# A change to a kernel

A Trainium2 kernel in raw Bass. Each change is traced through the code before it is run; then its result is given, and at the end why.

## The inputs

From the reference program:

~~~python
D_MODEL = 1024
BATCH = 1
SEQ = 1024
DEPTH = 2
DEC_BATCH = 8
DEC_SEQ = 16
PAST_LEN = 256
CHUNK = 64
N_A_LAYERS = DEPTH // 2
N_B_LAYERS = DEPTH - N_A_LAYERS
EPS = 1e-6
GLA_HEADS = 4
GLA_DK = D_MODEL // 2 // GLA_HEADS
GLA_DV = D_MODEL // GLA_HEADS
GLA_GATE_RANK = 16
GLA_TAU = 16.0
GLA_BLOCK = 64
GLA_IN = 2 * GLA_HEADS * GLA_DK + 2 * GLA_HEADS * GLA_DV + GLA_GATE_RANK
ATT_HEADS = 16
ATT_DH = D_MODEL // ATT_HEADS
N_PAST_CHUNKS = 8
BAND_PAST = N_PAST_CHUNKS * CHUNK
BAND = BAND_PAST + CHUNK
REL_CLIP = 128
NEG_INF = -1e30
D_FF = -(-8 * D_MODEL // (3 * 256)) * 256
kernel_name = "yoco_gla_chunkband_stream_step"
_drawn_inputs = setup_inputs
def setup_inputs(seed: int = 0) -> dict:
    key = jax.random.key(seed)
    ks = jax.random.split(key, 24)
    f32 = jnp.float32
    win = min(BAND_PAST, PAST_LEN)
    nrm = lambda k, shape, s: jax.random.normal(k, shape, f32) * s
    return {
        "x_prompt": nrm(ks[0], (BATCH, SEQ, D_MODEL), 1.0),
        "x_sample": nrm(ks[1], (DEC_BATCH, DEC_SEQ, D_MODEL), 1.0),
        "state_gla": nrm(ks[2], (N_A_LAYERS, DEC_BATCH, GLA_HEADS, GLA_DK, GLA_DV), 1.0),
        "cache_k": nrm(ks[3], (DEC_BATCH, win, ATT_HEADS, ATT_DH), 1.0),
        "cache_v": nrm(ks[4], (DEC_BATCH, win, ATT_HEADS, ATT_DH), 1.0),
        "norm_mix": 1.0 + nrm(ks[5], (DEPTH, D_MODEL), 0.02),
        "norm_ffn": 1.0 + nrm(ks[6], (DEPTH, D_MODEL), 0.02),
        "norm_final": 1.0 + nrm(ks[7], (D_MODEL,), 0.02),
        "gla_w_in": nrm(ks[8], (N_A_LAYERS, D_MODEL, GLA_IN), D_MODEL ** -0.5),
        "gla_w_gate2": nrm(ks[9], (N_A_LAYERS, GLA_GATE_RANK, GLA_HEADS * GLA_DK), GLA_GATE_RANK ** -0.5),
        "gla_b_gate": nrm(ks[10], (N_A_LAYERS, GLA_HEADS * GLA_DK), 0.1),
        "gla_norm": 1.0 + nrm(ks[11], (N_A_LAYERS, GLA_HEADS * GLA_DV), 0.02),
        "gla_w_out": nrm(ks[12], (N_A_LAYERS, GLA_HEADS * GLA_DV, D_MODEL), (GLA_HEADS * GLA_DV) ** -0.5),
        "kv_norm": 1.0 + nrm(ks[13], (D_MODEL,), 0.02),
        "w_kv": nrm(ks[14], (D_MODEL, 2 * ATT_HEADS * ATT_DH), D_MODEL ** -0.5),
        "attn_w_q": nrm(ks[15], (N_B_LAYERS, D_MODEL, ATT_HEADS * ATT_DH), D_MODEL ** -0.5),
        "attn_rel_bias": nrm(ks[16], (N_B_LAYERS, ATT_HEADS, 2 * REL_CLIP + 1), 0.5),
        "attn_w_out": nrm(ks[17], (N_B_LAYERS, ATT_HEADS * ATT_DH, D_MODEL), (ATT_HEADS * ATT_DH) ** -0.5),
        "ffn_w_gate": nrm(ks[18], (DEPTH, D_MODEL, D_FF), D_MODEL ** -0.5),
        "ffn_w_up": nrm(ks[19], (DEPTH, D_MODEL, D_FF), D_MODEL ** -0.5),
        "ffn_w_down": nrm(ks[20], (DEPTH, D_FF, D_MODEL), D_FF ** -0.5),
    }
def setup_inputs(seed=0):
    import zlib
    import numpy as np
    out = dict(_drawn_inputs(seed))
    spreads = {}
    factors = {'norm_ffn': 2.968, 'norm_final': 8.212, 'gla_norm': 4.575, 'kv_norm': 7.534}
    for name, (base, spread) in spreads.items():
        noise = np.random.default_rng([zlib.crc32(name.encode()), seed]).standard_normal(out[name].shape)
        drawn = base * np.exp(spread * noise) if base else spread * noise
        out[name] = __import__('jax').numpy.asarray(drawn.astype(out[name].dtype))
    for name, factor in factors.items():
        out[name] = (out[name] * factor).astype(out[name].dtype)
    return out
~~~

## The kernel

This version passes the check below. Parts that the changes do not touch are left out, as marked.

~~~python
from contextlib import ExitStack, contextmanager
import concourse.bass as bass
from concourse import mybir
F32 = mybir.dt.float32
F32R = mybir.dt.float32r
I32 = mybir.dt.int32
ALU = mybir.AluOpType
ACT = mybir.ActivationFunctionType
P = 128
D = 1024
DK = D // P
SEQ = 1024
DEC_B, DEC_S = 8, 16
DEC = DEC_B * DEC_S
TOK = SEQ + DEC
NT = TOK // P
GRP = 384
NG = TOK // GRP
EPS = 1e-6
GLA_H, GLA_DK, GLA_DV, GLA_BLOCK, GLA_TAU, RANK = 4, 128, 256, 64, 16.0, 16
STACK = 96
NQK, NV = GLA_H * GLA_DK, GLA_H * GLA_DV
# ... lines 23 to 33 left out
HALF = TOK // 2
GS, AHEAD = 3, 2
# ... lines 36 to 41 stand in the diff
    S.x_hi = ctx.enter_context(nc.sbuf_tensor(f"{tag}_x_hi", [P, DK, TOK], F32R))
    S.x_lo = ctx.enter_context(nc.sbuf_tensor(f"{tag}_x_lo", [P, DK, TOK], F32R))
def f32(ap):
    return ap.bitcast(F32)
@contextmanager
def semaphores(nc):
    made = []
    def sem(name):
        made.append(nc.alloc_semaphore(name))
        return made[-1]
# ... lines 52 to 54 left out
def product(pe, out, w_hi, w_lo, x_hi, x_lo, first, last):
    pe.matmul(out, w_hi, x_hi, start=first, stop=False)
    pe.matmul(out, w_lo, x_hi, start=False, stop=False)
    return pe.matmul(out, w_hi, x_lo, start=False, stop=last)
def begin(nc, S, a):
    with semaphores(nc) as sem:
        made, strip_in, strip_made, strip_kept = (
            sem(n) for n in ("consts_made", "strip_in", "strip_made", "strip_kept"))
        x_in = [sem(f"x_in{i}") for i in range(NT)]
        turned, taken = sem("x_turned"), sem("x_taken")
# ... lines 65 to 82 stand in the diff
            @block.sync
            def _(sp):
                for i in range(NT):
                    sp.dma_start(xt[:, i, :], rows[i]).then_inc(x_in[i], 16)
                    if i == 0:
                        sp.dma_start(S.gains[:, G_MIX0, :], a["norm_mix"][0].rearrange("(k p) -> p k", p=P),
                                     allow_slow_non_contiguous=True).then_inc(gain_in, 16)
# ... lines 90 to 97 stand in the diff
                pe.wait_ge(made, IDENT)
                for i in range(NT):
                    pe.wait_ge(x_in[i], 16)
                    if i >= 2:
                        pe.wait_ge(taken, i - 1)
# ... lines 103 to 123 stand in the diff
                    dve.wait_ge(turned, i + 1)
                    dve.tensor_copy(S.res[:, :, i * P:(i + 1) * P],
                                    ps[:, i % 2, :].rearrange("p (k t) -> p k t", t=P)).then_inc(taken, 1)
                    if i == 1:
                        dve.wait_ge(strip_in, 16)
# ... lines 129 to 134 stand in the diff
                def step(ins):
                    n[0] += 1
                    ins.then_inc(made, 1)
                    pool.wait_ge(made, n[0])
                step(pool.memset(S.ident[:], 0.0))
                step(pool.affine_select(S.ident[:], S.ident[:], [[-1, P]], ALU.not_equal, 1.0, base=0,
# ... lines 141 to 164 left out
                for x in (a_hi, a_lo):
                    pool.memset(x[:, :, 1::2].bitcast(F32), 0.0).then_inc(a_cleared, 1)
# ... lines 167 to 173 stand in the diff
        self.S, self.gain, self.sums, self.spread, self.final = S, gain, sums, spread, final
        self.squared, self.paired, self.added = sem(f"{tag}_squared"), sem(f"{tag}_paired"), sem(f"{tag}_added")
        self.summed, self.rooted, self.inverse = sem(f"{tag}_summed"), sem(f"{tag}_rooted"), sem(f"{tag}_inverse")
        self.diagonal, self.spread_out = sem(f"{tag}_diagonal"), sem(f"{tag}_spread")
        self.normed, self.rounded = sem(f"{tag}_normed"), sem(f"{tag}_rounded")
        self.low = [sem(f"{tag}_low{i}") for i in range(2)]
        self.work = ctx.enter_context(nc.sbuf_tensor(f"{tag}_work", [P, self.BUFS, GRP], F32))
        self.acc = ctx.enter_context(nc.sbuf_tensor(f"{tag}_acc", [P, NG, GRP], F32)) if acc is None else acc
        self.rms = ctx.enter_context(nc.sbuf_tensor(f"{tag}_rms", [P, NT], F32))
# ... lines 183 to 191 left out
    def squares(self, act):
        for q in range(NG * DK // 2):
            t, i = divmod(q, DK // 2)
            if q >= 2:
                act.wait_ge(self.added, q - 1)
            act.activation(self.work[:, q % 2 * 2:q % 2 * 2 + 2, :], self.S.res[:, 2 * i:2 * i + 2, t * GRP:(t + 1) * GRP],
                           ACT.Square).then_inc(self.squared, 1)
    def root(self, act):
        act.wait_ge(self.summed, NG)
        act.activation(self.rms[:], self.sums[:, :NT], ACT.Sqrt, bias=self.S.eps[:], scale=1.0 / D).then_inc(self.rooted, 1)
    def round(self, act):
        for c in range(NG * DK):
            act.wait_ge(self.normed, c + 1)
            act.copy(self.chunk(self.S.x_hi, c), self.work[:, c % self.BUFS, :]).then_inc(self.rounded, 1)
# ... lines 206 to 208 left out
    def sum_all(self, pe):
        for t in range(NG):
            pe.wait_ge(self.added, (t + 1) * DK // 2)
            for i in range(NG):
                tile = t * NG + i
                m = pe.matmul(self.sums[:, tile:tile + 1], self.acc[:, t, i * P:(i + 1) * P], self.S.ones[:, :1])
            m.then_inc(self.summed, 1)
    def spread_all(self, pe):
        for t in range(NG):
            pe.wait_ge(self.diagonal, t + 1)
            pe.matmul(self.spread[t], self.S.ones[:], self.acc[:, t, :]).then_inc(self.spread_out, 1)
# ... lines 220 to 222 left out
    def statistics(self, dve):
# ... lines 224 to 260 left out
    def split(self, engine, c):
        engine.wait_ge(self.rounded, c + 1)
        engine.tensor_tensor(self.chunk(self.S.x_lo, c), self.work[:, c % self.BUFS, :], f32(self.chunk(self.S.x_hi, c)),
                             ALU.subtract).then_inc(self.low[self.splitter(c)[0]], 1)
# ... lines 265 to 274 left out
class LateNorm(Norm):
    def __init__(self, nc, S, sem, ctx, tag, gain, sums, spread, acc=None):
        super().__init__(nc, S, sem, ctx, tag, gain, sums, [spread[t % len(spread)] for t in range(NG)], acc=acc)
        self.places = len(spread)
        self.kept = sem(f"{tag}_kept")
    def round(self, act, t):
        for c in range(t * DK, (t + 1) * DK):
            k = c % DK
            if self.gain is None:
                m = act.copy(self.chunk(self.S.x_hi, c), self.chunk(self.S.res, c))
            else:
                m = act.activation(self.chunk(self.S.x_hi, c), self.chunk(self.S.res, c), ACT.Copy,
                                   scale=self.S.gains[:, self.gain, k:k + 1])
            m.then_inc(self.rounded, 1)
# ... lines 289 to 291 left out
    def split(self, dve, t):
# ... lines 293 to 301 left out
    def keep(self, act):
        for t in range(NG):
            act.wait_ge(self.spread_out, t + 1)
            act.copy(self.work[:, t, :], self.spread[t]).then_inc(self.kept, 1)
    def spread_all(self, pe):
        for t in range(NG):
            pe.wait_ge(self.diagonal, t + 1)
            if t >= self.places:
                pe.wait_ge(self.kept, t - self.places + 1)
            pe.matmul(self.spread[t], self.S.ones[:], self.acc[:, t, :]).then_inc(self.spread_out, 1)
# ... lines 312 to 327 stand in the diff
            c = t * DK + DK - 1
            act.copy(self.chunk(self.S.x_hi, c), self.chunk(self.S.res, c)).then_inc(self.rounded, 1)
    def square_last(self, act, place):
        act.activation(place, self.S.res[:, DK - 1, :], ACT.Square).then_inc(self.squared, 1)
    def split(self, dve, t):
        for c in range(t * DK, (t + 1) * DK):
            if c % DK == DK - 1:
                dve.wait_ge(self.rounded, t + 1)
            x, hi, lo = (self.chunk(tensor, c) for tensor in (self.S.res, self.S.x_hi, self.S.x_lo))
            dve.tensor_tensor(lo, x, f32(hi), ALU.subtract).then_inc(self.low[0], 1)
# ... lines 338 to 341 left out
    def sum_all(self, pe):
        pe.wait_ge(self.added, 1)
        for tile in range(NT):
            t, i = divmod(tile, NG)
            m = pe.matmul(self.sums[:, tile:tile + 1], self.acc[:, t, i * P:(i + 1) * P], self.S.ones[:, :1])
        m.then_inc(self.summed, NG)
    def invert(self, dve):
# ... lines 349 to 369 left out
def fetch_out_operands(sp, dst, S, n):
    h, k, cols = O_PARTS[n]
    return sp.dma_start(dst[h][:, k, cols], S.o_rows.rearrange("(k p) t -> p k t", p=P)[
        :, k, h * HALF + cols.start:h * HALF + cols.stop])
def ffn(nc, S, tag, w_out, gain, w_gate, w_up, w_down, y_rows=None, first_weights=(), under_way=()):
    NB = 288
# ... lines 376 to 378 left out
    R, R_OUT = 9, 7
    LAST = FT - 1
    RUNS = [range(0, 4), range(4, 10), range(10, 16), range(16, 22)]
# ... lines 382 to 386 left out
    UNITS = [(c, m) for c in range(len(RUNS)) for m in range(DK)]
# ... lines 388 to 408 left out
    SEQ = [(i, n, b) for i in range(FT) for n, b in schedule(i)] + DOWN
# ... lines 410 to 416 left out
    MADE = ("u", "v", "c11", "w", "c22", "c12", "c21")
# ... lines 418 to 433 left out
    with semaphores(nc) as sem:
# ... lines 435 to 438 left out
        spilled = s("res_kept")
# ... lines 440 to 444 left out
        squared, gathered, summed, rooted, inverse = (s(n) for n in ("squared", "gathered", "summed", "rooted", "inverse"))
        last_squared, last_gathered = s("last_squared"), s("last_gathered")
        raw_in, down_in = some("raw_in"), some("down_in")
        first_sums, w_summed = s("first_sums"), s("w_summed")
# ... lines 449 to 463 left out
        with ExitStack() as ctx:
            x_sum = S.ahead
            x_lo = ctx.enter_context(nc.sbuf_tensor(f"{tag}_x_lo", [P, 2, 7, KH, NB], F32R))
            with nc.sbuf_tensor(f"{tag}_w_whole", [P, R_OUT, 512], F32) as w_sum:
                pass
            w_lo = ctx.enter_context(nc.sbuf_tensor(f"{tag}_w_lo", [P, R_OUT, 512], F32R))
            x_hi = ctx.enter_context(nc.sbuf_tensor(f"{tag}_x_hi", [P, 2, 7, KH, NB], F32R))
            w_hi = ctx.enter_context(nc.sbuf_tensor(f"{tag}_w_hi", [P, R_OUT, 512], F32R))
            y_rms = ctx.enter_context(nc.sbuf_tensor(f"{tag}_y_rms", [P, NT], F32))
            raw_0 = ctx.enter_context(nc.sbuf_tensor(f"{tag}_raw", [P, 2, D], F32))
            set_0 = ctx.enter_context(nc.sbuf_tensor(f"{tag}_set", [P, 5, NB], F32))
# ... lines 475 to 904 left out
                def square(h, m):
                    act.wait_ge(go_added, max(GO_DONE[h, m, g] for g in range(2)))
                    if m == 0 and h:
                        act.wait_ge(summed, 2)
                    elif m:
                        act.wait_ge(gathered, h * DK + m)
                    x = S.res[:, m, h * HT:(h + 1) * HT].rearrange("p (g t) -> p g t", g=2)
                    act.activation(squares if m else gather, x, ACT.Square).then_inc(squared, 1)
# ... lines 913 to 918 left out
                def root(t):
                    act.wait_ge(summed, t + 1)
                    act.activation(norm[t], norm[t], ACT.Sqrt, bias=S.eps[:], scale=1.0 / D).then_inc(rooted, 1)
# ... lines 922 to 1148 left out
                def invert(t):
                    dve.wait_ge(rooted, t + 1)
                    dve.reciprocal(norm[t], norm[t]).then_inc(inverse, 1)
# ... lines 1152 to 1273 left out
def mixer(nc, S, a, tag):
    H = GLA_H
    SAMPLE = NT - 1
    SLOTS = H * NT
    VW = GLA_DV
    VT = VW // P
    BLK = GLA_BLOCK
    NB = SEQ // BLK
    ST = 2
    STATES = 4
    HELD = 6
# ... lines 1285 to 1287 left out
    def items_of(s):
        h, i = at_slot(s)
        if h == H - 1:
            return [("g", h, i)]
# ... lines 1292 to 1307 stand in the diff
    def units_of(s):
        h, i = at_slot(s)
        if h + 1 == H:
            return []
        return {1: [("k", h + 1, 0)], 2: [("q", h + 1, 0)], 3: [("v", h + 1, c) for c in range(2)],
                SAMPLE: [("g", h + 1, c) for c in range(2)]}.get(i, [])
    def freed_by(x):
        kind, h, _ = x
# ... lines 1316 to 1341 left out
    FILL = {x: n for n, x in enumerate(FILLS)}
# ... lines 1343 to 1345 left out
    def outs_after(h, n):
        return h * NT + n // 2 + 1
# ... lines 1348 to 1354 stand in the diff
        done = {"a": s_("a_done"), "k": s_("kq_done"), "v": s_("v_done"), "g": s_("g_done")}
        done["q"] = done["k"]
        turn_filled = s_("turn_filled")
        taken = [s_(f"turn_taken{i}") for i in range(2)]
        softplus, decay, grown, scaled, lasts = (s_(n) for n in ("softplus", "decay", "grown", "scaled", "lasts"))
        prepared = s_("prepared")
        k2_made, spread_made, qz_made = s_("k2_made"), s_("spread_made"), s_("qz_made")
# ... lines 1362 to 1364 left out
        u_filled, stepped = s_("update_filled"), s_("stepped")
        o_filled, o_kept, squared = s_("out_filled"), s_("out_kept"), s_("squared")
        rooted, inverse, gated = s_("rooted"), s_("inverse"), s_("gated")
        m_ready = s_("mixed_ready")
        m_sent, st_in, st_out = S.mixed_sent, s_("state_in"), S.states_out
        with ExitStack() as ctx:
            def sb(name, shape, dt=F32):
# ... lines 1372 to 1380 stand in the diff
            o = flat[:, 4 * TOK:6 * TOK].rearrange("p (i d) -> p i d", d=VW)
            kq = flat[:, 6 * TOK:].rearrange("p (n t) -> p n t", t=TOK)
            acc = sb("squares", [P, NG, GRP])
            rank = sb("rank", [STACK, TOK], F32R)
            w2 = sb("w_gate2", [STACK, NQK], F32R)
# ... lines 1386 to 1400 left out
            sq = sb("square", [P, VW])
            ss, rms = sb("sums", [P, NT]), sb("rms", [P, NT])
# ... lines 1403 to 1414 stand in the diff
                     (G_FINAL, a["norm_final"]), (G_KV, a["kv_norm"]))
            def width(x):
                return VW if x[0] in "vg" else GRP
            def sums_bank(x):
                n = PLACE[x]
                place = (gps[:, 0], gps[:, 1], sps[:], ops[:], ups[:, 0], ups[:, 1])[n] if n < HELD else gps[:, n % 2]
# ... lines 1421 to 1425 left out
            def weights(x):
                kind, _, half = x
# ... lines 1428 to 1441 left out
            def _(sp):
                fetched = [MADE]
                def fetch(x):
                    kind, h, half = x
# ... lines 1446 to 1471 left out
                for x in UNITS[MADE:MADE + ST]:
                    fetch(x)
                sp.wait_ge(w2_cleared, 1)
                for n in range(3):
                    sp.dma_start(w2_raw[2 * n * RANK:(2 * n + 1) * RANK], a["gla_w_gate2"][0]).then_inc(w2_in, 16)
                sp.dma_start(bg[:], a["gla_b_gate"].rearrange("l (h p) -> p (l h)", p=P), allow_slow_non_contiguous=True
# ... lines 1478 to 1484 stand in the diff
                    sp.dma_start(S.gains[:, i, :], row.rearrange("(k p) -> p k", p=P),
                                 allow_slow_non_contiguous=True).then_inc(gains_in, 16)
# ... lines 1487 to 1507 left out
                sp.wait_ge(filled, len(ITEMS))
# ... lines 1509 to 1514 left out
                sp.dma_start(a["state_gla_prompt"][0, 0, H - 1, :, :], st_fin[:]).then_inc(st_out, 16)
                send_streams(H - 1, slice(0, DEC_B // 2))
# ... lines 1517 to 1523 stand in the diff
            def _(pool):
                def split_unit_(x):
                    u = UNIT[x]
                    hi, lo = weights(x)
                    pool.wait_ge(w_rounded, u - MADE + 1)
                    pool.tensor_tensor(lo, staged(x), f32(hi), ALU.subtract).then_inc(w_split, 1)
                def make_k2(n):
# ... lines 1531 to 1536 left out
                    blocks, length, first = block_tokens(i)
# ... lines 1538 to 1578 left out
            def _(pe):
                def piece(x, first, last_):
                    kind, h, t = x
                    n = PLACE[x]
# ... lines 1583 to 1589 stand in the diff
                            pe.wait_ge(done[ITEMS[old][0]], COUNT[ITEMS[old]])
                    dst = sums_bank(x)
                    for k in range(first, last_):
                        if kind in "vg":
                            cols, w = slice(t * P, (t + 1) * P), slice(k % 4 * VW, (k % 4 + 1) * VW)
                            m = product(pe, dst, S.x_hi[:, k, cols], S.x_lo[:, k, cols], wv_hi[:, k // 4, w],
                                        wv_lo[:, k // 4, w], k == 0, k == DK - 1)
                        else:
# ... lines 1598 to 1600 left out
                            cols, w = slice(t * GRP, (t + 1) * GRP), slice(k * wide, (k + 1) * wide)
# ... lines 1602 to 1611 left out
                def fill(x):
# ... lines 1613 to 1628 left out
                def scores(s):
# ... lines 1630 to 1638 left out
                    cols = slice(i * P, (i + 1) * P)
# ... lines 1640 to 1662 left out
                def out(s):
# ... lines 1664 to 1681 left out
                    else:
# ... lines 1683 to 1685 left out
                        for n in range(DEC_B):
                            r = slice(n // 2 * 2 * DEC_S, (n // 2 + 1) * 2 * DEC_S)
# ... lines 1688 to 1704 stand in the diff
                    run = items_of(s)
                    fills = fills_of(s)
# ... lines 1707 to 1725 left out
            def _(act):
                def round_weights(x):
                    u = UNIT[x]
                    if freed_by(x) is not None:
                        act.wait_ge(filled, freed_by(x) + 1)
                    act.wait_ge(loaded[u % ST], 16 * ((u - MADE) // ST + 1))
                    act.copy(weights(x)[0], staged(x)).then_inc(w_rounded, 1)
                def take_v(x):
                    _, h, i = x
                    act.wait_ge(filled, PLACE[x] + 1)
# ... lines 1736 to 1747 stand in the diff
                    act.wait_ge(o_kept, s + 1)
                    if i == 0 and h:
                        act.wait_ge(rooted, h)
                    if s:
                        act.wait_ge(squared, s)
                    act.activation(sq[:], o[:, i, :], ACT.Square, accum_out=ss[:, i:i + 1]).then_inc(squared, 1)
                def root(h, part):
                    act.wait_ge(squared, h * NT + part.stop)
                    if h:
                        act.wait_ge(gated, h * NT)
                    act.activation(rms[:, part], ss[:, part], ACT.Sqrt, bias=S.eps[:], scale=1.0 / VW).then_inc(rooted, 1)
                def take(x):
# ... lines 1760 to 1772 left out
                    else:
# ... lines 1774 to 1776 left out
                        for j in range(VT):
                            m = act.activation(mix[:, n % 3, j, :], src[:, j * P:(j + 1) * P], ACT.Copy,
                                               scale=ng[:, h * VT + j:h * VT + j + 1])
# ... lines 1780 to 1782 left out
                def decays(n):
                    is_taken(act, ("l", n))
                    act.activation(ln[:], ln[:], ACT.Exp, scale=-1.0).then_inc(softplus, 1)
                    act.wait_ge(softplus, 3 * n + 2)
                    act.activation(ln[:], ln[:], ACT.Ln, bias=1.0).then_inc(softplus, 1)
                def grow(n):
                    act.wait_ge(decay, 3 * n + 3)
                    if n:
                        act.wait_ge(done["q"], COUNT["q", (n - 1) // NG, (n - 1) % NG])
# ... lines 1792 to 1815 stand in the diff
                take(("k", 0))
                for s in range(SLOTS):
                    h, i = at_slot(s)
                    run, fills = items_of(s), fills_of(s)
                    if i == 0 and h:
                        root(h - 1, slice(0, NT))
# ... lines 1822 to 1846 left out
            def _(dve):
                def take_rank(t):
                    x = ("a", 0, t)
                    cols, high, low = slice(t * GRP, (t + 1) * GRP), slice(0, 4 * RANK), slice(4 * RANK, STACK)
# ... lines 1851 to 1861 left out
                def decays(n):
# ... lines 1863 to 1952 left out
                def gate_out(n):
                    h, i = at_slot(n)
                    last_head = h == H - 1
                    if i % NG == 0 if last_head else i == 0:
                        part = slice(i, i + NG if last_head else NT)
                        dve.wait_ge(rooted, norms_before(h, i))
                        dve.reciprocal(rms[:, part], rms[:, part]).then_inc(inverse, 1)
                        dve.wait_ge(inverse, norms_before(h, i))
                        dve.wait_ge(done["g"], COUNT["g", h, part.stop - 1])
                    if n >= 3:
# ... lines 1963 to 1969 stand in the diff
                dve.memset(reset[:, 0, ::BLK], 0.0).then_inc(prepared, 1)
# ... lines 1971 to 1990 stand in the diff
                    mask(s)
                    if i < SAMPLE:
# ... lines 1993 to 2013 left out
def attention(nc, S, a, tag):
# ... lines 2015 to 2017 left out
    SLOTS = PAIRS * TILES
# ... lines 2019 to 2024 left out
    VW = 2 * P
# ... lines 2026 to 2051 left out
    BEGIN = [(kind, 0, t) for kind in "kq" for t in range(NG)] + [("v", 0, i) for i in range(NT)]
# ... lines 2053 to 2066 left out
    EARLY = [("k", 0, 0), ("q", 0, 0), ("v", 0, 0), ("v", 0, 1)]
    SOON = [("k", 1, 0), ("q", 1, 0), ("v", 1, 0), ("v", 1, 1)]
    MADE = 2
    UNITS = EARLY + SOON + [x for s in range(SLOTS) for x in units_of(s)]
    UNIT = {x: n for n, x in enumerate(UNITS)}
    def freed_by(x):
        kind, n, _ = x
# ... lines 2074 to 2093 left out
    with semaphores(nc) as sem:
        spilled = sem("att_res_kept")
        loaded = [sem(f"att_w_loaded{i}") for i in range(ST)]
        w_scaled, w_rounded, w_split = sem("att_w_scaled"), sem("att_w_rounded"), sem("att_w_split")
        filled = sem("att_sums_filled")
# ... lines 2099 to 2103 left out
        exped, inverse, scaled = sem("att_exp"), sem("att_inverse"), sem("att_probs")
        turn_filled = sem("att_turn_filled")
        taken = [sem(f"att_turn_taken{i}") for i in range(2)]
# ... lines 2107 to 2110 left out
        with ExitStack() as ctx:
            def sb(name, shape, dt=F32):
                return ctx.enter_context(nc.sbuf_tensor(f"att_{name}", shape, dt))
            def pb(name, shape):
                return ctx.enter_context(nc.psum_tensor(f"att_{name}", shape, F32))
            sb("front", [P, (4 * DK * TOK * 2 + 4 * (2 * WIDE + 3 * 2 * D + 4 * WIDE)) // 4])
            S.x_hi, S.x_lo = S.att_x_hi, S.att_x_lo
            stage, w_hi, w_lo, probs, bias = S.att_stage, S.att_w_hi, S.att_w_lo, S.att_probs, S.att_bias
            wv_hi, wv_lo = sb("wv_hi", [P, 2, D], F32R), sb("wv_lo", [P, 2, D], F32R)
# ... lines 2120 to 2501 left out
                def round_weights(x):
                    u = UNIT[x]
                    hi, lo, slot = weights(x)
                    if freed_by(x) is not None:
                        act.wait_ge(filled, freed_by(x) + 1)
                    act.wait_ge(w_scaled, u - MADE + 1)
                    act.copy(hi[:, slot, :], stage[:, u % ST, :]).then_inc(w_rounded, 1)
                def take_v(x):
                    _, m, i = x
                    act.wait_ge(filled, PLACE[x] + 1)
                    if m >= 2 and i == 0:
                        act.wait_ge(v_sent[m % 2], m // 2 * 32)
                        act.wait_ge(turn_filled, FILL["o", ((m - 1) * 2 - 1) * TILES + SAMPLE, 1] + 1)
                    act.activation(v_rows[:, m % 2, i, :], sums_bank(PLACE[x], VW), ACT.Copy,
                                   scale=norm.rms[:, i:i + 1]).then_inc(v_done, 1)
# ... lines 2517 to 2611 left out
            def _(dve):
                def take_qk(x):
                    kind, p, t = x
                    cols = slice(t * GRP, (t + 1) * GRP)
# ... lines 2616 to 2679 left out
def build(nc, a):
    with ExitStack() as ctx:
        def sb(name, shape, dt=F32):
            return ctx.enter_context(nc.sbuf_tensor(name, shape, dt))
        def dram(name, shape):
            return nc.dram_tensor(name, shape, F32, kind="Internal").ap()
        S = Shared()
        with nc.sbuf_tensor("spare_below", [P, 2 * TOK], F32), nc.sbuf_tensor("spare", [P, 2, 2, 512], F32R) as S.spare:
            pass
        S.res = sb("res", [P, DK, TOK])
# ... lines 2690 to 2695 stand in the diff
            def first(name, shape, dt=F32):
                return front.enter_context(nc.sbuf_tensor(f"mix_{name}", shape, dt))
# ... lines 2698 to 2703 stand in the diff
            S.att_x_hi, S.att_x_lo = early("x_hi", [P, DK, TOK], F32R), early("x_lo", [P, DK, TOK], F32R)
            S.att_bias = early("bias", [P, 2, BAND_T * P])
            S.att_stage = early("w_stage", [P, 2, D])
            S.att_w_hi, S.att_w_lo = early("w_hi", [P, 2, D], F32R), early("w_lo", [P, 2, D], F32R)
            S.att_probs = early("probs", [P, 2, 2, BAND_T * P])
        S.o_rows = dram("o_rows", [D, TOK])
        S.res_rows = dram("res_rows", [P, DK, TOK])
        S.hid_rows = dram("hid_rows", [D_FF // P, P, TOK])
        S.strip_rows = dram("strip_rows", [HEADS, STRIP])
        S.strips = dram("strips", [HEADS, P, STRIP])
        S.caches_kept, S.strips_kept = nc.alloc_semaphore("caches_kept"), nc.alloc_semaphore("strips_kept")
# ... lines 2715 to 2720 stand in the diff
        ffn(nc, S, "f0", a["gla_w_out"][0], G_FFN0, a["ffn_w_gate"][0], a["ffn_w_up"][0], a["ffn_w_down"][0],
            first_weights=((a["w_kv"], G_KV), (a["attn_w_q"][0], G_MIX1)),
# ... lines 2723 to 2749 left out
~~~

## The check

Each version is built for the chip and then run in the instruction-level simulator with its race detector on. The run must end, and the outputs must be finite and agree with the reference within bounds. A version can fail by a data race, a semaphore race, a deadlock, NaN or inf, wrong values, a read of memory that it has not written, or a refusal by the build. The simulator fills memory that was never written with NaN and refuses most reads of bytes that still belong to an earlier tile.

## Change 1, to the kernel above

~~~diff
--- before.py
+++ after.py
@@ -36,6 +36,7 @@
 O_PARTS = [(h, slice(c * (DK // 2), (c + 1) * (DK // 2)), slice(g * (HALF // 2), (g + 1) * (HALF // 2)))
            for h in range(2) for g in range(2) for c in range(2)]
 G_MIX0, G_MIX1, G_FFN0, G_FFN1, G_FINAL, G_KV = range(6)
+RES_PAIRS = [slice(0, 2), slice(6, 8), slice(2, 4), slice(4, 6)]
 class Shared:
     pass
 def operands(nc, S, ctx, tag):
@@ -65,18 +66,24 @@
         gain_in, a_in = sem("first_gain_in"), sem("a_w_in")
         rounded, a_rounded, a_split = sem("x_rounded"), sem("a_w_rounded"), sem("a_w_split")
         a_cleared = sem("a_w_cleared")
+        wv_in = [sem(f"first_v_in{i}") for i in range(2)]
+        wv_rounded, wv_split = sem("first_v_rounded"), sem("first_v_split")
+        squared, lowered = sem("x_squared"), sem("x_lowered")
         with ExitStack() as ctx:
-            ctx.enter_context(nc.sbuf_tensor("begin_front", [P, 2 * DK * TOK + 6 * D], F32))
+            ctx.enter_context(nc.sbuf_tensor("begin_front", [P, 2 * DK * TOK + 10 * D], F32))
+            a_rows = ctx.enter_context(nc.sbuf_tensor("a_w_rows", [P, DK * RANK], F32))
+            squares = ctx.enter_context(nc.sbuf_tensor("x_squares", [P, D], F32))
             table = ctx.enter_context(nc.sbuf_tensor("bias_table", [HEADS, 2 * CLIP + 1], F32))
             strip = ctx.enter_context(nc.sbuf_tensor("bias_strip", [HEADS, STRIP], F32))
             xt = ctx.enter_context(nc.sbuf_tensor("x_rows", [P, NT, D], F32))
             ps = ctx.enter_context(nc.psum_tensor("x_ps", [P, 2, D], F32))
+            a_sums = ctx.enter_context(nc.psum_tensor("first_rank_ps", [P, 512], F32))
             block = ctx.enter_context(nc.Block())
             rows = [a["x_prompt"][0, i * P:(i + 1) * P, :] for i in range(NT - 1)]
             rows.append(a["x_sample"].rearrange("b s d -> (b s) d"))
             IDENT = 2
             w_in = a["gla_w_in"][0].rearrange("(k p) n -> p k n", p=P)
-            a_raw = S.mix_stage[:, 0, :DK * RANK]
+            a_raw = a_rows[:]
             a_hi, a_lo = (w[:, 0, :DK * STACK].rearrange("p (k c n) -> p k c n", k=DK, c=STACK // RANK)
                           for w in (S.mix_w_hi, S.mix_w_lo))
             a_thrice = a_raw.rearrange("p (k n) -> p k n", n=RANK).unsqueeze(2).to_broadcast([P, DK, 3, RANK])
@@ -90,8 +97,14 @@
                         sp.dma_start(table[:], a["attn_rel_bias"][0]).then_inc(strip_in, 16)
                     if i == 3:
                         sp.dma_start(a_raw.rearrange("p (k n) -> p k n", n=RANK), w_in[:, :, GLA_IN - RANK:]).then_inc(a_in, 16)
+                for half in range(2):
+                    sp.dma_start(S.mix_stage[:, half, :].rearrange("p (k n) -> p k n", n=GLA_DV),
+                                 w_in[:, 4 * half:4 * half + 4, 2 * NQK:2 * NQK + GLA_DV]).then_inc(wv_in[half], 16)
                 sp.wait_ge(strip_made, 2)
                 sp.dma_start(S.strip_rows, strip[:]).then_inc(strip_kept, 16)
+                sp.wait_ge(taken, NT)
+                for n, pair in enumerate(RES_PAIRS):
+                    sp.dma_start(S.res_rows[:, pair], S.res[:, pair]).then_inc(S.res_kept[n], 16)
                 sp.wait_ge(strip_kept, 16)
             @block.tensor
             def _(pe):
@@ -103,21 +116,37 @@
                     for k in range(DK):
                         t = pe.transpose(ps[:, i % 2, k * P:(k + 1) * P], xt[:, i, k * P:(k + 1) * P], S.ident[:])
                     t.then_inc(turned, 1)
+                pe.wait_ge(a_split, 1)
+                for k in range(DK):
+                    pe.wait_ge(lowered, k + 1)
+                    w = slice(k * STACK, (k + 1) * STACK)
+                    m = product(pe, a_sums[:STACK, :GRP], S.mix_w_hi[:, 0, w], S.mix_w_lo[:, 0, w],
+                                S.mix_x_hi[:, k, :GRP], S.mix_x_lo[:, k, :GRP], k == 0, k == DK - 1)
+                m.then_inc(S.first_filled, 1)
             @block.scalar
             def _(act):
+                def square(i):
+                    act.wait_ge(x_in[i], 16)
+                    if i:
+                        act.wait_ge(squared, i)
+                    act.activation(squares[:], xt[:, i, :], ACT.Square, accum_out=S.first_sums[:, i:i + 1]).then_inc(squared, 1)
+                EARLY = 5
+                for i in range(EARLY):
+                    square(i)
                 act.wait_ge(gain_in, 16)
-                for t in range(2):
-                    act.wait_ge(taken, NG * (t + 1))
-                    for k in range(DK):
-                        cols = slice(t * GRP, (t + 1) * GRP)
-                        m = act.activation(S.mix_x_hi[:, k, cols], S.res[:, k, cols], ACT.Copy,
-                                           scale=S.gains[:, G_MIX0, k:k + 1])
-                    m.then_inc(rounded, 1)
-                    if t == 0:
-                        act.wait_ge(a_in, 16)
-                        act.wait_ge(a_cleared, 2)
-                        act.copy(a_hi[:, :, ::2], a_thrice).then_inc(a_rounded, 1)
-                act.wait_ge(rounded, 2)
+                act.wait_ge(taken, NG)
+                for k in range(DK):
+                    act.activation(S.mix_x_hi[:, k, :GRP], S.res[:, k, :GRP], ACT.Copy,
+                                   scale=S.gains[:, G_MIX0, k:k + 1]).then_inc(rounded, 1)
+                act.wait_ge(a_in, 16)
+                act.wait_ge(a_cleared, 2)
+                act.copy(a_hi[:, :, ::2], a_thrice).then_inc(a_rounded, 1)
+                for half in range(2):
+                    act.wait_ge(wv_in[half], 16)
+                    act.copy(S.mix_wv_hi[:, half, :], S.mix_stage[:, half, :]).then_inc(wv_rounded, 1)
+                for i in range(EARLY, NT):
+                    square(i)
+                act.wait_ge(squared, NT)
             @block.vector
             def _(dve):
                 for i in range(NT):
@@ -129,6 +158,11 @@
                         dve.tensor_scalar(strip[:, STRIP_C:], table[:, ::-1], -1.0, None, ALU.mult).then_inc(strip_made, 1)
                         dve.tensor_scalar(strip[:, :STRIP_C], table[:, 2 * CLIP:].to_broadcast([HEADS, STRIP_C]), -1.0,
                                           None, ALU.mult).then_inc(strip_made, 1)
+                for k in range(DK):
+                    dve.wait_ge(rounded, k + 1)
+                    dve.scalar_tensor_tensor(S.mix_x_lo[:, k, :GRP], S.res[:, k, :GRP], S.gains[:, G_MIX0, k:k + 1],
+                                             f32(S.mix_x_hi[:, k, :GRP]), ALU.mult, ALU.subtract).then_inc(lowered, 1)
+                dve.wait_ge(lowered, DK)
             @block.gpsimd
             def _(pool):
                 n = [0]
@@ -167,7 +201,12 @@
                 pool.wait_ge(a_cleared, 2)
                 pool.wait_ge(a_rounded, 1)
                 pool.tensor_tensor(a_lo[:, :, ::2], a_thrice, f32(a_hi[:, :, ::2]), ALU.subtract).then_inc(a_split, 1)
+                for half in range(2):
+                    pool.wait_ge(wv_rounded, half + 1)
+                    pool.tensor_tensor(S.mix_wv_lo[:, half, :], S.mix_stage[:, half, :], f32(S.mix_wv_hi[:, half, :]),
+                                       ALU.subtract).then_inc(wv_split, 1)
                 pool.wait_ge(a_split, 1)
+                pool.wait_ge(wv_split, 2)
 class Norm:
     BUFS = 4
     def __init__(self, nc, S, sem, ctx, tag, gain, sums, spread, final=False, acc=None):
@@ -312,16 +351,39 @@
     def ready(self, pe, t):
         pe.wait_ge(self.low[0], (t + 1) * DK)
 class FirstNorm(LateNorm):
+    def __init__(self, nc, S, sem, ctx, tag, gain, spread, acc):
+        super().__init__(nc, S, sem, ctx, tag, gain, None, spread, acc)
+        self.rms = S.first_rms
+    def root(self, act):
+        act.activation(self.rms[:], self.S.first_sums[:], ACT.Sqrt, bias=self.S.eps[:], scale=1.0 / D
+                       ).then_inc(self.rooted, 1)
+    def invert(self, dve):
+        dve.wait_ge(self.rooted, 1)
+        dve.reciprocal(self.rms[:], self.rms[:]).then_inc(self.inverse, 1)
+        dve.wait_ge(self.inverse, 1)
+        for t in range(NG):
+            dve.tensor_tensor(self.acc[:, t, :].rearrange("p (i c) -> p i c", c=P),
+                              self.S.ident[:].unsqueeze(1).to_broadcast([P, NG, P]),
+                              self.rms[:, t * NG:(t + 1) * NG].unsqueeze(2).to_broadcast([P, NG, P]),
+                              ALU.mult).then_inc(self.diagonal, 1)
     def split(self, dve, t):
         for c in range(t * DK, (t + 1) * DK):
             k = c % DK
-            if t == NG - 1:
-                dve.wait_ge(self.rounded, k + 1)
+            dve.wait_ge(self.rounded, c - DK + 1)
             x, hi, lo = (self.chunk(tensor, c) for tensor in (self.S.res, self.S.x_hi, self.S.x_lo))
             dve.scalar_tensor_tensor(lo, x, self.S.gains[:, self.gain, k:k + 1], f32(hi), ALU.mult, ALU.subtract
                                      ).then_inc(self.low[0], 1)
+    def keep(self, act, t):
+        act.wait_ge(self.spread_out, t + 1)
+        act.copy(self.work[:, t, :], self.spread[t]).then_inc(self.kept, 1)
+    def spread_out_of(self, pe, t):
+        pe.wait_ge(self.diagonal, t + 1)
+        if t >= self.places:
+            pe.wait_ge(self.kept, t - self.places + 1)
+        pe.matmul(self.spread[t], self.S.ones[:], self.acc[:, t, :]).then_inc(self.spread_out, 1)
     def ready(self, pe, t, k=DK - 1):
-        pe.wait_ge(self.low[0], t * DK + k + 1)
+        if t:
+            pe.wait_ge(self.low[0], (t - 1) * DK + k + 1)
 class PreparedNorm(LateNorm):
     def round_last(self, act):
         for t in range(NG):
@@ -1292,16 +1354,16 @@
         text = FILL_PLAN[i]
         out = [(text[c], h if text[c] == "g" else h + 1, int(text[c + 1])) for c in range(0, len(text), 2)]
         return out
-    BEGIN = [("a", 0, t) for t in range(NG)] + [("v", 0, i) for i in range(NT)] + \
-        [(kind, 0, t) for t in range(NG) for kind in "kq"]
+    BEGIN = [x for t in range(NG) for x in [("a", 0, t)] + [("v", 0, NG * t + i) for i in range(NG)]]
+    BEGIN += [(kind, 0, t) for t in range(NG) for kind in "kq"]
     ITEMS = BEGIN + [x for s in range(SLOTS) for x in items_of(s)]
     PLACE = {x: n for n, x in enumerate(ITEMS)}
     COUNT = {}
     for kinds in ("a", "kq", "v", "g"):
         COUNT.update({x: n + 1 for n, x in enumerate(x for x in ITEMS if x[0] in kinds)})
-    UNITS = [("a", 0, 0), ("v", 0, 0), ("v", 0, 1), ("k", 0, 0), ("q", 0, 0), ("g", 0, 0), ("g", 0, 1)]
+    UNITS = [("v", 0, 0), ("v", 0, 1), ("q", 0, 0), ("k", 0, 0), ("g", 0, 0), ("g", 0, 1)]
     EARLY = len(UNITS)
-    MADE = 1
+    MADE = 2
     for h_ in range(1, H):
         UNITS += [("k", h_, 0), ("q", h_, 0)] + [(kind, h_, c) for kind in "vg" for c in range(2)]
     UNIT = {x: n for n, x in enumerate(UNITS)}
@@ -1348,7 +1410,7 @@
     with semaphores(nc) as sem:
         def s_(name):
             return sem(f"{tag}_{name}")
-        spilled, small_in, gains_in = s_("res_kept"), s_("small_in"), s_("gains_in")
+        small_in, gains_in = s_("small_in"), s_("gains_in")
         loaded = [s_(f"w_loaded{i}") for i in range(ST)]
         w_rounded, w_split = s_("w_rounded"), s_("w_split")
         filled = s_("sums_filled")
@@ -1372,9 +1434,9 @@
                 return ctx.enter_context(nc.sbuf_tensor(f"{tag}_{name}", shape, dt))
             def pb(name, shape):
                 return ctx.enter_context(nc.psum_tensor(f"{tag}_{name}", shape, F32))
-            sb("front", [P, 2 * DK * TOK + 6 * D])
+            sb("front", [P, 2 * DK * TOK + 10 * D])
             S.x_hi, S.x_lo, stage, w_hi, w_lo = S.mix_x_hi, S.mix_x_lo, S.mix_stage, S.mix_w_hi, S.mix_w_lo
-            wv_hi, wv_lo = sb("wv_hi", [P, 2, D], F32R), sb("wv_lo", [P, 2, D], F32R)
+            wv_hi, wv_lo = S.mix_wv_hi, S.mix_wv_lo
             flat = S.res[:].rearrange("p k t -> p (k t)")
             v = flat[:, :2 * TOK].rearrange("p (i d) -> p i d", d=VW)
             gate = flat[:, 2 * TOK:4 * TOK].rearrange("p (i d) -> p i d", d=VW)
@@ -1403,12 +1465,12 @@
             og = sb("out_gated", [P, 3, VW])
             w2_raw = og[:STACK].rearrange("p n d -> p (n d)")[:, :NQK]
             mix = sb("mixed", [P, 3, VT, P])
-            gps = pb("sums_ps", [P, 2, 512])
             sps, ops = pb("score_ps", [P, 512]), pb("out_ps", [P, 512])
             ups = pb("update_ps", [P, 2, 512])
+            gps = pb("sums_ps", [P, 2, 512])
             tps = pb("turn_ps", [P, 2, 512])
             stream_banks = (sps[:], ops[:], ups[:, 0, :], ups[:, 1, :])
-            norm = FirstNorm(nc, S, sem, ctx, f"{tag}_norm", G_MIX0, tps[:, 0, :], [tps[:, 1, :GRP]], acc)
+            norm = FirstNorm(nc, S, sem, ctx, f"{tag}_norm", G_MIX0, [tps[:, 0, :GRP], tps[:, 1, :GRP]], acc)
             block = ctx.enter_context(nc.Block())
             w_in = a["gla_w_in"][0].rearrange("(k p) n -> p k n", p=P)
             gains = ((G_MIX1, a["norm_mix"][1]), (G_FFN0, a["norm_ffn"][0]), (G_FFN1, a["norm_ffn"][1]),
@@ -1478,7 +1540,6 @@
                              ).then_inc(small_in, 16)
                 sp.dma_start(ng[:], a["gla_norm"].rearrange("l (n p) -> p (l n)", p=P), allow_slow_non_contiguous=True
                              ).then_inc(small_in, 16)
-                sp.dma_start(S.res_rows, S.res[:]).then_inc(spilled, 16)
                 for x in UNITS[MADE + ST:EARLY]:
                     fetch(x)
                 for i, row in gains:
@@ -1517,7 +1578,8 @@
                 send_streams(H - 1, slice(DEC_B // 2, DEC_B))
                 for r in range(3):
                     sp.wait_ge(m_sent[r], 16 * len(range(r, SLOTS - NT + 2 * NG, 3)))
-                sp.wait_ge(spilled, 16)
+                for n in range(len(RES_PAIRS)):
+                    sp.wait_ge(S.res_kept[n], 16)
                 sp.wait_ge(S.strips_kept, 4 * 16)
                 sp.wait_ge(gains_in, 16 * len(gains))
             @block.gpsimd
@@ -1583,7 +1645,7 @@
                     if first == 0:
                         if h == 0 and kind == "v":
                             norm.ready(pe, t // NG)
-                        if t == 0 and kind != "a":
+                        if t == 0 and UNIT.get(x if kind == "k" else (kind, h, 0), 0) >= MADE:
                             pe.wait_ge(w_split, UNIT[kind, h, 1 if kind in "vg" else 0] - MADE + 1)
                         old = n - HELD if HELD <= n < HELD + 2 else n - 2 if n >= HELD else None
                         if old is not None:
@@ -1688,17 +1750,22 @@
                             m = pe.matmul(dst[r], qz[:, n, :], st_s[:, n, :], start=False, stop=n % 2 == 1,
                                           tile_position=(0, r.start))
                     m.then_inc(o_filled, 1)
-                for x in BEGIN[:HELD]:
+                pe.wait_ge(S.first_filled, 1)
+                pe.sem_inc(filled, 1)
+                LAST_V = BEGIN.index(("v", 0, NT - 1))
+                for x in BEGIN[1:LAST_V]:
                     piece(x, 0, DK)
-                norm.sum_all(pe)
-                norm.spread_all(pe)
-                for x in BEGIN[HELD:NG + NT]:
-                    piece(x, 0, DK)
+                    if x[0] == "v" and x[2] % NG == NG - 1:
+                        for t in ((0, 1), (2,))[x[2] // NG]:
+                            norm.spread_out_of(pe, t)
+                pe.wait_ge(norm.kept, NG)
+                fill(("l", 0))
+                piece(BEGIN[LAST_V], 0, DK)
                 for t in range(NG):
-                    pe.wait_ge(norm.kept, NG)
-                    fill(("l", t))
-                    for x in BEGIN[NG + NT + 2 * t:NG + NT + 2 * t + 2]:
-                        piece(x, 0, DK)
+                    piece(("k", 0, t), 0, DK)
+                    if t + 1 < NG:
+                        fill(("l", t + 1))
+                    piece(("q", 0, t), 0, DK)
                 fill(("k", 0))
                 for s in range(SLOTS):
                     h, i = at_slot(s)
@@ -1736,12 +1803,18 @@
                     if h:
                         act.wait_ge(o_filled, (h - 1) * NT + i + 1)
                         act.wait_ge(u_filled, (h - 1) * NT + i + 1)
+                    elif i == 0:
+                        act.wait_ge(norm.inverse, 1)
+                        act.wait_ge(norm.low[0], (NG - 1) * DK)
+                        act.wait_ge(S.res_kept[0], 16)
                     act.activation(v[:, i, :], sums_bank(x), ACT.Copy, scale=norm.rms[:, i:i + 1]).then_inc(done["v"], 1)
                 def take_gate(x):
                     _, h, i = x
                     act.wait_ge(filled, PLACE[x] + 1)
                     if h:
                         act.wait_ge(gated, (h - 1) * NT + i + 1)
+                    elif i == 0:
+                        act.wait_ge(S.res_kept[2], 16)
                     act.activation(gate[:, i, :], sums_bank(x), ACT.Silu, scale=norm.rms[:, i:i + 1]).then_inc(done["g"], 1)
                 def square(s):
                     h, i = at_slot(s)
@@ -1792,24 +1865,28 @@
                         act.wait_ge(lasts, n)
                     act.activation(eb[:, 0, :], b_sum[:], ACT.Exp, scale=1.0 / GLA_TAU).then_inc(grown, 1)
                     act.activation(eb[:, 1, :], b_sum[:], ACT.Exp, scale=-1.0 / GLA_TAU).then_inc(grown, 1)
-                norm.round(act, NG - 1)
-                for x in UNITS[MADE:3]:
-                    round_weights(x)
-                norm.squares(act)
                 norm.root(act)
-                norm.keep(act)
-                act.wait_ge(norm.inverse, 1)
-                act.wait_ge(spilled, 16)
-                for x in UNITS[3:5]:
-                    round_weights(x)
+                for t in range(1, NG):
+                    norm.round(act, t)
                 act.wait_ge(small_in, 32)
                 act.wait_ge(w2_in, 48)
                 act.copy(w2[:], w2_raw).then_inc(w2_made, 1)
-                for i in range(NT):
+                round_weights(("q", 0, 0))
+                norm.keep(act, 0)
+                norm.keep(act, 1)
+                for i in range(2 * NG):
                     take_v(("v", 0, i))
-                for x in UNITS[5:EARLY]:
+                norm.keep(act, 2)
+                round_weights(("k", 0, 0))
+                for i in range(2 * NG, NT - 1):
+                    take_v(("v", 0, i))
+                take(("l", 0))
+                decays(0)
+                grow(0)
+                take_v(("v", 0, NT - 1))
+                for x in UNITS[4:EARLY]:
                     round_weights(x)
-                for t in range(NG):
+                for t in range(1, NG):
                     take(("l", t))
                     decays(t)
                     grow(t)
@@ -1963,7 +2040,9 @@
                         dve.wait_ge(turn_filled, FILL["o", n - 3] + 1)
                     dve.scalar_tensor_tensor(og[:, n % 3, :], o[:, i, :], rms[:, i:i + 1], gate[:, i, :], ALU.mult,
                                              ALU.mult).then_inc(gated, 1)
-                norm.split(dve, 0)
+                norm.invert(dve)
+                for t in range(1, NG):
+                    norm.split(dve, t)
                 dve.memset(sc[:], 0.0).then_inc(prepared, 1)
                 dve.memset(reset[:], 1.0).then_inc(prepared, 1)
                 dve.wait_ge(prepared, 2)
@@ -1971,20 +2050,20 @@
                 dve.memset(reset[:, 1, :2 * P:BLK], 0.0).then_inc(prepared, 1)
                 dve.memset(reset[:, 1, 2 * P::DEC_S], 0.0).then_inc(prepared, 1)
                 dve.wait_ge(prepared, 5)
-                for t in range(1, NG):
-                    norm.split(dve, t)
-                norm.statistics(dve)
-                dve.wait_ge(norm.kept, NG)
-                dve.wait_ge(spilled, 16)
                 low = slice(2 * RANK, 3 * RANK)
                 dve.wait_ge(w2_made, 1)
                 dve.tensor_tensor(w2[low], w2_raw[low], f32(w2[low]), ALU.subtract).then_inc(w2_made, 1)
                 for t in range(NG):
+                    dve.wait_ge(norm.kept, t + 1)
                     take_rank(t)
+                dve.wait_ge(S.res_kept[1], 16)
+                dve.wait_ge(S.res_kept[3], 16)
+                decays(0)
                 for t in range(NG):
-                    decays(t)
                     scales(t)
                     take_kq(("k", 0, t))
+                    if t + 1 < NG:
+                        decays(t + 1)
                     take_kq(("q", 0, t))
                 for s in range(SLOTS):
                     h, i = at_slot(s)
@@ -2690,6 +2769,7 @@
         S.ident, S.ones, S.eps = sb("ident", [P, P]), sb("ones", [P, P]), sb("eps", [P, 1])
         S.causal, S.stream, S.own_mask = sb("causal", [P, 2, P]), sb("stream", [P, DEC_B]), sb("own_mask", [P, 2, P])
         S.gains = sb("gains", [P, 6, DK])
+        S.first_sums, S.first_rms = sb("first_sums", [P, NT]), sb("first_rms", [P, NT])
         with nc.sbuf_tensor("first_operands", [P, 2, 7, DK // 2, HALF // 2], F32) as S.ahead:
             pass
         with ExitStack() as front:
@@ -2698,6 +2778,7 @@
             S.mix_x_hi, S.mix_x_lo = first("x_hi", [P, DK, TOK], F32R), first("x_lo", [P, DK, TOK], F32R)
             S.mix_stage = first("w_stage", [P, 2, D])
             S.mix_w_hi, S.mix_w_lo = first("w_hi", [P, 2, D], F32R), first("w_lo", [P, 2, D], F32R)
+            S.mix_wv_hi, S.mix_wv_lo = first("wv_hi", [P, 2, D], F32R), first("wv_lo", [P, 2, D], F32R)
         with ExitStack() as front:
             def early(name, shape, dt=F32):
                 return front.enter_context(nc.sbuf_tensor(f"att_{name}", shape, dt))
@@ -2715,6 +2796,8 @@
         S.ahead_go, S.ahead_o = ([nc.alloc_semaphore(f"{n}{i}") for i in range(AHEAD)] for n in ("ahead_go", "ahead_o"))
         S.mixed_sent = [nc.alloc_semaphore(f"mixed_sent{i}") for i in range(3)]
         S.states_out = nc.alloc_semaphore("states_out")
+        S.res_kept = [nc.alloc_semaphore(f"res_kept{n}") for n in range(len(RES_PAIRS))]
+        S.first_filled = nc.alloc_semaphore("first_filled")
         S.turned_sent = [nc.alloc_semaphore(f"turned_sent{i}") for i in range(3)]
         begin(nc, S, a)
         mixer(nc, S, a, "mix")
~~~

### Trace

1. Hunks in order:
- `RES_PAIRS` gives four slices of `S.res`.
- `begin` gains sems `wv_in`, `wv_rounded`, `wv_split`, `squared`, `lowered`; buffers `a_rows`, `squares`, `a_sums`; a front 4*D words larger.
- SP loads two v weight halves and sends `S.res` in four DMAs on `S.res_kept`. PE computes item a0. ACT squares `xt` rows. DVE lowers group 0. Pool splits wv.
- `FirstNorm`: own `root`, `invert`, `keep`, `spread_out_of`; shifted counts in `split` and `ready`.
- `mixer`: BEGIN interleaved, UNITS now v,v,q,k,g,g with MADE=2, `gps` moved after `ups`, two spread banks, `spilled` replaced, PE/ACT/DVE prologues reordered.
- `build`: `first_sums`, `first_rms`, `mix_wv_hi/lo`, `res_kept`, `first_filled`.

2. Addresses. `first(...)` allocates x_hi, x_lo (2*DK*TOK words), stage, w_hi, w_lo (6*D), wv_hi, wv_lo (4*D): 2*DK*TOK+10*D, equal to both `begin_front` and `sb("front")`. All start after the same constants, so the named views lie inside the reserved front. Bytes in `begin`: res 36864, front 114688, xt 36864, squares 4096, a_rows 512, table 1028, constants about 3.5 KiB: near 197.6 thousand before `strip`, whose length is not printed. The usable partition is about 208 KiB by the Trainium skill's SBUF page, leaving over 14 KiB for a strip. No shortage is shown.

3. Banks. `ps` is [P,2,1024] fp32 = banks 0-3, `a_sums` is bank 4. In the mixer sps=0, ops=1, ups=2,3, gps=4,5, tps=6,7. `sums_bank` of n=0 is `gps[:, 0]`, bank 4. Does a0's result sit where `take_rank(0)` reads? Yes: [:STACK, :GRP] of bank 4, in the row form given by a STACK-wide stationary slice.

4. PE part of `begin`. `pe.wait_ge(a_split, 1)`: Pool's split follows `a_rounded` and `a_cleared` 2. `lowered` k+1 follows DVE's wait on `rounded` k+1, which ACT raises per k. Gains reach DVE through ACT's `gain_in` wait, then `rounded`. Group 0 needs `taken` 3, and ACT waits it. Last trip k=7: stop=True, inc `first_filled`. The mixer's PE waits that, then `pe.sem_inc(filled, 1)`. The PSUM page warns that a sequencer increment does not prove a preceding matmul complete; here the completion increment `first_filled` is waited first, so filled=1 is honest, and no other PE increment of `filled` is in flight.

5. Statistics. ACT Square with accum into `first_sums[:, i]`, `squared` i waited between uses of `squares`, final wait 9. Rows are tokens on partitions, so column i holds tile i. `root` writes sqrt, `invert` waits `rooted` 1, takes the reciprocal, waits `inverse` 1, then builds ident times rms. Ones-matmul gives each column its token's value: acc[p, i*128+c] is nonzero only at p=c. The values agree with the old norm.

6. Spill. `sp.wait_ge(taken, NT)` precedes the four DMAs, each with its own semaphore, so 16 means landed. v is k 0:2 -> kept[0], gate k 2:4 -> kept[2], o k 4:6 -> kept[3], kq k 6:8 -> kept[1]. `take_v` i=0 waits [0], `take_gate` i=0 waits [2], DVE waits [1] and [3] before `decays(0)`. Is anything else a view of res? The printed views cover all eight; lines 1386-1400 are not printed. SP waits all four at the end.

7. Are residual readers finished before v overwrites res? `take_v` i=0 waits `norm.low[0]` at (NG-1)*DK=16. `split` for c=8..23 waits `rounded` c-7 = 1..16, matching `round` for t=1,2. So both ACT and DVE reads are over. DVE's kq writes come after kept>=3, which ACT raises after `take_v(0..5)`, hence after low 16. `ready` t=1 waits k+1, up to 8; t=2 up to 16. Group 0 was lowered in `begin`, and DVE there ends on `lowered` 8. v items call `ready`; the per-k form for a items is in lines 1598-1600, left out.

8. Bank reuse with new order: n0 a0, 1-3 v0-2, 4 a1, 5 v3, 6 v4, 7 v5, 8 a2, 9-11 v6-8, 12 k0, 13 q0. n6 waits a0 taken: DVE needs kept 1; ACT keep(0) needs spread_out 1, issued after n3 with `diagonal` 1. n7 waits v0. Spread t=2 after n7 waits kept 1. n8 waits v4; n9 v5; n10 a2 (kept 3, already possible as spread 2 was issued); n11 v6; n12 v7; n13 v8. a1 and v1-v3 in banks 0-3 are consumed before n10's and n13's waits pass, since ACT and DVE take them in order, so scores find free banks.

9. Does ACT stall against PE? ACT: keep 0,1, v0-v5, keep 2, k weights, v6, v7, l0, `grow(0)`, v8. `fill(("l", 0))` is before n11, with kept 3 waited, so tps0 no longer holds spread 2. `grow(0)` waits decay 3 from DVE `decays(0)`, which needs a2 taken and kept DMAs; neither depends on v8. Then k0, l1, q0, k1, l2, q1, k2, q2. DVE `decays(1)` after k0 needs l1 exponentiated; ACT reaches it after g weights, whose stages need w_split of q and k. `grow(1)` waits q0 taken, which DVE does after `decays(1)`; q0 is filled once v8 is taken. Third trip the same. No cycle.

10. Weights. q is u=2: loaded[0]>=16, w_rounded 1; k is u=3: loaded[1], 2. k0 tests `UNIT.get(("k",0,0))`=3>=2 and waits w_split 2; q0 waits 1; v0 is 0 and a defaults to 0, so no wait; g waits 4. In later heads v, g, k, q all exceed MADE. wv halves came through `begin`, where Pool waits `wv_split` 2.

11. Could k's rounding overwrite the a weights in `mix_w_hi[:, 0]` before a2 reads them? keep(2) only proves PE passed v5, not a2; formerly keep stood after all a items. What protects it is `freed_by`, waited by `round_weights` before writing; its body (from line 1316) and the slot choice in `weights` (1428-1441) are left out. If it names a2, the wait is filled 9, and a2 needs v4 taken, already behind ACT. The printed lines neither break nor prove this, so it stays the chief risk. q is rounded earlier still, so must use the other slot or fail; the unit swap is consistent with q in slot 1.

12. Weighing: the counts, banks and values traced agree, and no fault follows from the printed lines. The riskiest new access is k's weight rounding against a2, guarded by `act.wait_ge(filled, freed_by(x) + 1)`; next is v overwriting res, closed by `act.wait_ge(S.res_kept[0], 16)` and the low wait. The forecast is that the version passes; a data race on the w_hi slot would be the first alternative.

Verdict before the run: it passes the check (chance of passing: 71 in 100).

### Result

The version read memory that it had not written, or went out of bounds.

~~~text
RuntimeError: Attempt to read data for psum tensor mix_sums_ps (id: 6) accessed memory that's potentially conflicting with
  - first_rank_ps (line 80, 
~~~

## Why change 1 failed

Another version passed the same check. Against the failing version:

~~~diff
--- before.py
+++ after.py
@@ -77,7 +77,7 @@
             strip = ctx.enter_context(nc.sbuf_tensor("bias_strip", [HEADS, STRIP], F32))
             xt = ctx.enter_context(nc.sbuf_tensor("x_rows", [P, NT, D], F32))
             ps = ctx.enter_context(nc.psum_tensor("x_ps", [P, 2, D], F32))
-            a_sums = ctx.enter_context(nc.psum_tensor("first_rank_ps", [P, 512], F32))
+            ctx.enter_context(nc.psum_tensor("first_rank_ps", [P, 2, 512], F32))
             block = ctx.enter_context(nc.Block())
             rows = [a["x_prompt"][0, i * P:(i + 1) * P, :] for i in range(NT - 1)]
             rows.append(a["x_sample"].rearrange("b s d -> (b s) d"))
@@ -120,7 +120,7 @@
                 for k in range(DK):
                     pe.wait_ge(lowered, k + 1)
                     w = slice(k * STACK, (k + 1) * STACK)
-                    m = product(pe, a_sums[:STACK, :GRP], S.mix_w_hi[:, 0, w], S.mix_w_lo[:, 0, w],
+                    m = product(pe, S.mix_sums_ps[:STACK, 0, :GRP], S.mix_w_hi[:, 0, w], S.mix_w_lo[:, 0, w],
                                 S.mix_x_hi[:, k, :GRP], S.mix_x_lo[:, k, :GRP], k == 0, k == DK - 1)
                 m.then_inc(S.first_filled, 1)
             @block.scalar
@@ -1467,7 +1467,8 @@
             mix = sb("mixed", [P, 3, VT, P])
             sps, ops = pb("score_ps", [P, 512]), pb("out_ps", [P, 512])
             ups = pb("update_ps", [P, 2, 512])
-            gps = pb("sums_ps", [P, 2, 512])
+            pb("sums_front", [P, 2, 512])
+            gps = S.mix_sums_ps
             tps = pb("turn_ps", [P, 2, 512])
             stream_banks = (sps[:], ops[:], ups[:, 0, :], ups[:, 1, :])
             norm = FirstNorm(nc, S, sem, ctx, f"{tag}_norm", G_MIX0, [tps[:, 0, :GRP], tps[:, 1, :GRP]], acc)
@@ -2770,6 +2771,8 @@
         S.causal, S.stream, S.own_mask = sb("causal", [P, 2, P]), sb("stream", [P, DEC_B]), sb("own_mask", [P, 2, P])
         S.gains = sb("gains", [P, 6, DK])
         S.first_sums, S.first_rms = sb("first_sums", [P, NT]), sb("first_rms", [P, NT])
+        with nc.psum_tensor("sums_below", [P, 4, 512], F32), nc.psum_tensor("mix_sums_ps", [P, 2, 512], F32) as S.mix_sums_ps:
+            pass
         with nc.sbuf_tensor("first_operands", [P, 2, 7, DK // 2, HALF // 2], F32) as S.ahead:
             pass
         with ExitStack() as front:
~~~

In `begin`, PE puts item a0 into `a_sums`, a PSUM tensor named `first_rank_ps`. `x_ps` takes 2*1024*4 = 8192 bytes, banks 0-3, so `a_sums` is bank 4. In `mixer`, `sps` and `ops` take banks 0 and 1, `ups` 2 and 3, and `gps = pb("sums_ps", [P, 2, 512])` banks 4 and 5. `sums_bank` of item 0 is `gps[:, 0]`, the same bank 4 under another name. PE never writes item 0 there in `mixer`: it only waits `S.first_filled` and does `pe.sem_inc(filled, 1)`. The first read of `mix_sums_ps` bank 4, likely DVE's in `take_rank(0)`, finds bytes that still belong to `first_rank_ps`. The rule is the check's own: it refuses most reads of bytes that still belong to an earlier tile. The message names both tensors, not the instruction.

The repair allocates `mix_sums_ps` once in `build`, above the four-bank `sums_below`, writes a0 through `S.mix_sums_ps[:STACK, 0, :GRP]` and reads it as `gps = S.mix_sums_ps`; `first_rank_ps` and `sums_front` only reserve banks 4 and 5. Bank, matmuls and order are unchanged, so it satisfies the ownership check and cures no data fault. On a chip the value should be there: the Trainium skill's PSUM page says nothing resets data within a process, and `first_filled` orders the read (not run). Only the checker objects.

The trace in hindsight. Step 3 went wrong. It asked "Does a0's result sit where `take_rank(0)` reads?" and closed on "Yes: [:STACK, :GRP] of bank 4", taking an equal address as enough. The check also asks whose bytes they are. `first_rank_ps` is written and `mix_sums_ps` read, and `BEGIN[1:LAST_V]` skips item 0, so nothing writes the bank under the second name first. The change itself showed the pattern for SBUF: `S.mix_wv_hi` and `S.mix_wv_lo` are made once in `build` and used under that name on both sides, with `begin_front` and `front` as mere placeholders; the new PSUM handover alone had two names.

Step 12 then ranked the weight slot in `mix_w_hi` as the riskiest access, although a0's handover was a certain failure. The weight-slot doubt of step 11 concerns lines the repair leaves as they are, and the version with them passed, so it is not a second fault in the simulator. The bank, byte and semaphore counts of steps 2, 7, 8 and 10 hold on recount.

To carry over. When a change passes a result in SBUF or PSUM from one phase to the next, check that writer and reader use the same tensor object, not merely the same address: this simulator refuses most such reads otherwise, even when the order is sound.
